# A change to a kernel

A Trainium2 kernel in raw Bass. Each change is traced through the code before it is run; then its result is given, and at the end why.

## The inputs

From the reference program:

~~~python
D_MODEL = 1024
BATCH = 1
SEQ = 1024
DEPTH = 1
GRID_W = 64
CTX_LEN = 256
N_BRANCH = 4
CONF_D = 512
CONF_K = 31
SSD_D = 768
SSD_HEADS = 12
SSD_HEAD_DIM = 64
SSD_GROUPS = 4
SSD_HPG = SSD_HEADS // SSD_GROUPS
SSD_STATE = 128
SSD_CONV_K = 3
SSD_CHUNK = 128
SSD_BC = SSD_GROUPS * SSD_STATE
SSD_XBC = SSD_D + 2 * SSD_BC
SSD_PROJ = SSD_D + SSD_XBC + 2 * SSD_HEADS
HY_D = 512
HY_ORDER = 2
HY_SHORT_K = 3
HY_EMB = 33
HY_BANDS = (HY_EMB - 1) // 2
HY_HID = 64
HY_N_FILT = HY_ORDER * 2 * HY_D
HY_MIN_DECAY = math.log(1e-2) / 1.5
HY_MAX_DECAY = math.log(1e-2) / 0.3
SC_D = 512
SC_K = 3
OFF_A = 0
OFF_B = OFF_A + 2 * CONF_D
OFF_C = OFF_B + SSD_PROJ
OFF_D = OFF_C + 3 * HY_D
OFF_G = OFF_D + 3 * SC_D
PROJ_TOTAL = OFF_G + N_BRANCH * D_MODEL
MOE_GROUPS = 4
MOE_EPG = 8
MOE_EXPERTS = MOE_GROUPS * MOE_EPG
MOE_TOP_K = 2
MOE_FF = 512
MOE_BLOCK = 128
DN_ALPHA = (2 * DEPTH) ** 0.25
DN_BETA = (8 * DEPTH) ** -0.25
LN_EPS = 1e-5
F32 = jnp.float32
~~~

The reference program's inputs, by name, type and shape:

~~~text
x: float32 [1, 1024, 1024]
c: float32 [1, 1024]
ctx: float32 [1, 256, 1024]
c_ctx: float32 [1024]
w_mod: float32 [1, 1024, 6144]
b_mod: float32 [1, 6144]
ln_g: float32 [1, 2, 1024]
ln_b: float32 [1, 2, 1024]
w_in: float32 [1, 1024, 10776]
conf_dw_w: float32 [1, 31, 512]
conf_dw_b: float32 [1, 512]
conf_ln_g: float32 [1, 512]
conf_ln_b: float32 [1, 512]
ssd_conv_w: float32 [1, 3, 1792]
ssd_conv_b: float32 [1, 1792]
ssd_a_log: float32 [1, 2, 12]
ssd_dt_bias: float32 [1, 2, 12]
ssd_d: float32 [1, 12]
ssd_norm_g: float32 [1, 768]
hy_short_w: float32 [1, 3, 1536]
hy_short_b: float32 [1, 1536]
hy_w1: float32 [1, 33, 64]
hy_b1: float32 [1, 64]
hy_w2: float32 [1, 64, 64]
hy_b2: float32 [1, 64]
hy_freq: float32 [1, 2, 64]
hy_w3: float32 [1, 64, 2048]
hy_bias: float32 [1, 2, 512]
sc_conv_w: float32 [1, 3, 512]
w_branch_a: float32 [1, 512, 1024]
w_branch_b: float32 [1, 768, 1024]
w_branch_c: float32 [1, 512, 1024]
w_branch_d: float32 [1, 512, 1024]
w_out: float32 [1, 1024, 1024]
rt_group_w: float32 [1, 1024, 4]
rt_group_b: float32 [1, 4]
rt_expert_w: float32 [1, 1024, 32]
rt_expert_b: float32 [1, 32]
ex_w_gate: float32 [1, 32, 1024, 512]
ex_w_up: float32 [1, 32, 1024, 512]
ex_w_down: float32 [1, 32, 512, 1024]
~~~

## The kernel

This version passes the check below. Parts that the changes do not touch are left out, as marked.

~~~python
import math
from dataclasses import dataclass
from contextlib import ExitStack, contextmanager
import numpy as np
import concourse.bass as bass
from concourse import mybir
F32 = mybir.dt.float32
F32R = mybir.dt.float32r
I32 = mybir.dt.int32
ALU = mybir.AluOpType
ACT = mybir.ActivationFunctionType
AX = mybir.AxisListType
# ... lines 13 to 26 left out
CHUNKS = T // P
# ... lines 28 to 171 left out
        before, steps = self.start, self.steps
# ... lines 173 to 295 left out
def stage_front(k, q_tok, scratch, base_at):
# ... lines 297 to 306 left out
    with k.stage("front") as (sb, sem):
# ... lines 308 to 368 left out
        with nc.Block() as block:
# ... lines 370 to 388 left out
            def _(pe):
# ... lines 390 to 450 left out
                def turn(m):
# ... lines 452 to 456 left out
                    for c in range(CHUNKS):
# ... lines 458 to 753 left out
SCRATCH = {
    "spectra": [UNITS, P, 2, RADIX, HALF_C],
    "xbc_chan": [2 * GROUPS, P, T],
    "xbc_tok": [CHUNKS + CTX_CHUNKS, P, SSD_D + GROUPS * P],
    "z_tok": [CHUNKS, P, SSD_D],
# ... lines 759 to 761 left out
    "cum_rows": [2, 2, CHUNKS * HEADS, P],
# ... lines 763 to 776 left out
def ssd_scan_stages(k, merged):
    with ExitStack() as ctx:
        sb = k.resident(ctx)
        n = CHUNKS + CTX_CHUNKS
# ... lines 781 to 783 left out
def stage_ssd(k, dt, scratch):
# ... lines 785 to 788 left out
    n_all = CHUNKS + CTX_CHUNKS
    H2, CUMS = 2 * HEADS, CHUNKS * HEADS
# ... lines 791 to 801 left out
    with k.stage("ssd") as (sb, sem):
# ... lines 803 to 854 left out
        def store_z(eng, m, done):
            t, at = turn_no(m), (m - 1 - convs) * P
            eng.wait_ge(turned_ready, reads_until(m) + 2)
            eng.dma_start(a["z_tok"][:, :, at:at + P].rearrange("c p m -> p c m"),
                          turned[:, t % 2, 0:CHUNKS, :]).then_inc(done, 16)
# ... lines 860 to 882 left out
        grown, summed, mixed, off_read, state_done, y_begun, y_done, scan_dve = (sem(x) for x in (
            "grown", "summed", "mixed", "off_read", "state_done", "y_begun", "y_done", "scan_dve"))
        state_first, out_first, skip_added = sem("state_first"), sem("out_first"), sem("skip_added")
        early = [(0, CHUNKS), (1, CHUNKS + 1), (0, CHUNKS + 1), (1, CHUNKS)] + [(0, c) for c in range(CHUNKS - 1)]
# ... lines 887 to 889 left out
        def chunk(n):
            return CHUNKS - 1 - n
# ... lines 892 to 924 left out
        with nc.Block() as block:
            @block.sync
            def _(sp):
# ... lines 928 to 936 left out
                for n in range(1, CHUNKS):
# ... lines 938 to 956 left out
            def _(pe):
# ... lines 958 to 1003 left out
                def turn_cumulative():
                    pe.wait_ge(turned_ready, reads_until(convs + 1))
                    for f in range(2):
                        mm = nc.tensor.transpose(ps[0:CUMS, 6, f * P:(f + 1) * P],
                                                 cum[:, f * CHUNKS // 2:(f + 1) * CHUNKS // 2, :, :].rearrange(
                                                     "p c d h -> p (c d h)"), k.const("ident"))
                    mm.then_inc(cum_turned, 1)
                def turn(m):
# ... lines 1012 to 1019 left out
                    for c in range(CHUNKS):
# ... lines 1021 to 1029 left out
                    pe.wait_ge(xend_ready, m + 1)
                    for g in range(GROUPS):
                        mm = nc.tensor.matmul(sums(g // 2)[:, (g % 2) * 192:(g % 2 + 1) * 192],
                                              b_tok[:, b, g * P:(g + 1) * P], xend[:, b, g * 192:(g + 1) * 192],
                                              start=True, stop=True)
                    mm.then_inc(state_mm, 1)
                def early_state(m):
                    if m:
                        pe.wait_ge(state_read, 2 * m)
                    pe.wait_ge(in_early[m % 2], 32 * (m // 2 + 1))
                    chunk_state(m, m % 2, early_sum)
                step_rows()
                for m in range(1, items):
                    project(m)
                    if m == 1:
                        turn_raw()
                    if m == turning + 2:
                        turn_cumulative()
                    for e in early_at(m)[:1]:
                        early_state(e)
                    if m >= 2 and turns(m - 1):
                        turn(m - 1)
                    for e in early_at(m)[1:]:
                        early_state(e)
                turn(items - 1)
                def segments(n, u):
                    at_bank = SEG[(6 * n + u) % 3]
                    if 6 * n + u >= 3:
                        pe.wait_ge(grown, 6 * n + u - 2)
                    quad, d = u // 2, u % 2
                    pe.wait_ge(in_rows[quad], 16 * (n + 1))
                    out = ps[:, at_bank, :].rearrange("p (h f t) -> p h f t", h=4, f=2)
                    given = rows[:, d, quad * QUAD:(quad + 1) * QUAD].rearrange("p (h f t) -> p h f t", h=4, f=2)
                    for f in range(2):
                        mm = nc.tensor.matmul(out[:, :, f, :], allowed(d, f), given[:, :, f, :], start=True, stop=True)
                    mm.then_inc(seg_mm, 1)
                def states_out(n, d):
                    b = n % 2
                    state = state_in(chunk(n)) if d == 0 else state_b[:, b, :]
                    for g in range(GROUPS):
                        mm = nc.tensor.matmul(ps[:, 5 + g // 2, (g % 2) * 192:(g % 2 + 1) * 192],
                                              c_chan[:, b, g, :], state[:, g * 192:(g + 1) * 192], start=True, stop=True)
                    mm.then_inc(off_mm, 1)
                def diagonal(n, q):
                    pe.wait_ge(mixed, 2 * n + q + 1)
                    pe.wait_ge(in_state[n % 2] if n else state_first, 32 * max((n + 1) // 2, 1))
                    for e in range(6):
                        h = 6 * q + e
                        mm = nc.tensor.matmul(ps[:, 3 + q, e * HD:(e + 1) * HD], grow_f[:, n % 2, h, :],
                                              xs[:, n % 2, h * HD:(h + 1) * HD], start=True, stop=True)
                    mm.then_inc(diag_mm, 1)
                def forward_out(n):
                    pe.wait_ge(in_out[n % 2] if n else out_first, 32 * max((n + 1) // 2, 1))
                    pe.wait_ge(state_done, n + 1)
                    states_out(n, 0)
                pe.wait_ge(rounded, 8)
                segments(0, 0)
                segments(0, 1)
                pe.wait_ge(turned_ready, reads_until(items - 1) + 2)
                segments(0, 2)
                forward_out(0)
                segments(0, 3)
                for n in range(CHUNKS):
                    b = n % 2
                    if n:
                        pe.wait_ge(mixed, 2 * n)
                    for g in range(GROUPS):
                        mm = nc.tensor.matmul(ps[:, 2, g * P:(g + 1) * P], b_chan[:, b, g, :], c_chan[:, b, g, :],
                                              start=True, stop=True)
                    mm.then_inc(cb_mm, 1)
                    segments(n, 4)
                    pe.wait_ge(off_read, 2 * n + 1)
                    states_out(n, 1)
                    segments(n, 5)
                    if n:
                        pe.wait_ge(y_done, n)
                    diagonal(n, 0)
                    pe.wait_ge(off_read, 2 * n + 2)
                    if n + 1 < CHUNKS:
                        pe.wait_ge(in_state[n % 2] if n else state_first, 32 * max((n + 1) // 2, 1))
# ... lines 1110 to 1119 stand in the diff
                    t = turn_no(m)
                    act.wait_ge(turned_mm, t + 1)
                    if t >= 2:
                        act.wait_ge(tok_out[t % 2], 16 * (t // 2))
                    for h in range(2):
                        nc.scalar.copy(turned[:, t % 2, 4 * h:4 * h + 4, :],
                                       ps[:, 6 + h, :].rearrange("p (c m) -> p c m", c=4)).then_inc(turned_ready, 1)
                    if with_ctx(m):
                        nc.scalar.copy(turned[:, t % 2, CHUNKS:, :],
                                       ps[:, banks(m) + 2, CTX:2 * CTX].rearrange("p (c m) -> p c m", c=CTX_CHUNKS)
                                       ).then_inc(turned_ready, 1)
                def free_shaped(m):
                    if m >= 3:
                        if turns(m - 2):
                            act.wait_ge(turned_mm, turn_no(m - 2) + 1)
                        if 6 < m - 2 <= convs:
                            b = (m - 2) % 2
                            act.wait_ge(chan_out[b], 16 * sum(q % 2 == b for q in range(7, m - 1)))
                for m in range(2):
                    split_weights(k, act, None, base, m, upper, cast, w_split)
                act.wait_ge(uc_in, 16)
                for kt in range(KT):
                    nc.scalar.activation(uc[:, kt, :], uc[:, kt, :], ACT.Identity, bias=k.mod[:, kt, 1:2],
                                         scale=k.mod[:, 8 + kt, 1:2]).then_inc(uc_shaped, 1)
                act.wait_ge(uc_shaped, KT)
                nc.scalar.copy(uc_upper[:, :, :], uc[:, :, :]).then_inc(uc_cast, 1)
                act.wait_ge(small_in, 32)
                nc.scalar.activation(a_log[:, :], a_log[:, :], ACT.Exp).then_inc(rate_ready, 1)
                act.wait_ge(abs_ready, 2)
                nc.scalar.activation(neg[:, :, :], neg[:, :, :], ACT.Exp).then_inc(exp_ready, 1)
                act.wait_ge(exp_ready, 1)
                nc.scalar.activation(neg[:, :, :], neg[:, :, :], ACT.Ln, bias=1.0).then_inc(ln_ready, 1)
                act.wait_ge(step_ready, 1)
                nc.scalar.activation(heads(log_step), heads(step), ACT.Ln).then_inc(log_step_ready, 1)
                for m in range(1, items):
                    act.wait_ge(ring.freed, ring.done(base + m - 1))
                    b0, b = banks(m), m % 2
                    both = ps[:, b0:b0 + 2, :].rearrange("p b n -> p (b n)")
                    if is_conv(m):
                        if m >= 3:
                            act.wait_ge(convolved, m - 2)
                        else:
                            act.wait_ge(dve, 1)
                        ins = nc.scalar.copy(line[:, b, 1:T + 1], both)
                        if with_ctx(m):
                            ins = nc.scalar.copy(line[:, b, ctx_at + 1:ctx_at + 1 + CTX], ps[:, b0 + 2, 0:CTX])
                        ins.then_inc(lined, 1)
                        if m + 2 < items:
                            split_weights(k, act, None, base, m + 1, upper, cast, w_split)
                        if m == 2:
                            act.wait_ge(cum_read, 3)
                            nc.scalar.activation(tmp[:, :, :], chunks_of(total_at), ACT.Exp).then_inc(act_done, 1)
                            nc.scalar.activation(heads(to_end), heads(to_end), ACT.Exp).then_inc(act_done, 1)
                            nc.scalar.activation(heads(dt["exp_cum"]), heads(cum), ACT.Exp).then_inc(act_done, 1)
                        if m >= 2 and turns(m - 1):
                            evacuate_turned(m - 1)
                        act.wait_ge(convolved, m)
                        free_shaped(m)
                        size = width if with_ctx(m) else T
                        nc.scalar.activation(shaped[:, b, 0:size], conv[:, b, 0:size], ACT.Silu,
                                             bias=k.col("ssd_conv_b", m - 1)).then_inc(shaped_ready, 1)
                    else:
                        free_shaped(m)
                        nc.scalar.activation(shaped_z[:, b, :], both, ACT.Silu).then_inc(shaped_ready, 1)
                        act.wait_ge(shaped_ready, m)
                        act.sem_inc(lined, 1)
                        if m + 2 < items:
                            split_weights(k, act, None, base, m + 1, upper, cast, w_split)
                        if turns(m - 1):
                            evacuate_turned(m - 1)
                nc.scalar.preload_act_table(ACT.Exp)
                evacuate_turned(items - 1)
                act.wait_ge(dt_ready, 1)
                def grow(n, u):
                    quad, d = u // 2, u % 2
                    act.wait_ge(seg_mm, 6 * n + u + 1)
                    if n == 0 and u == 5:
                        act.wait_ge(last_out, 32)
                    if n >= 2 and d == 0:
                        act.wait_ge(diag_mm, 2 * (n - 2) + min(quad, 1) + 1)
# ... lines 1200 to 1207 left out
                for n in range(CHUNKS):
# ... lines 1209 to 1211 left out
            def _(v):
# ... lines 1213 to 1224 left out
                ch.step(tt(tmp[:, 0:CHUNKS, :].rearrange("p (q c) j -> p q c j", c=2), raw_turned_at,
                           bias[:, :].unsqueeze(1).unsqueeze(1).broadcast_to([P, CHUNKS // 2, 2, H2]), ALU.add))
                ch.step(nc.vector.tensor_copy(tmp[:, CHUNKS:, :], raw_ctx_at[:, 1, :, :]))
                ch.wait()
                ch.step(tt(tmp[:, CHUNKS:, :], tmp[:, CHUNKS:, :], raw_ctx_at[:, 0, :, :], ALU.add))
                ch.wait()
                ch.step(tt(tmp[:, CHUNKS:, :], tmp[:, CHUNKS:, :],
# ... lines 1232 to 1259 left out
                def early_state(m):
# ... lines 1261 to 1263 left out
                    if d == 0 and c == CHUNKS // 2:
# ... lines 1265 to 1269 left out
                            nc.vector.tensor_copy(dst[:, h, :], early_sum(h)).then_inc(state_read, 1)
                        v.wait_ge(state_read, 2 * (m + 1))
                        return
                    old = state_b[:, 0, :] if d else state_in(c if c < CHUNKS else 0)
                    new = state_b[:, 0, :] if d else state_in(c + 1 if c < CHUNKS else 0)
                    sc.step(tt(by_head(new), by_head(old), per_head(at("total", c, d)), ALU.mult))
                    sc.wait()
                    v.wait_ge(state_mm, m + 1)
                    for h in range(2):
                        tt(as_halves(new)[:, h, :], as_halves(new)[:, h, :], early_sum(h), ALU.add).then_inc(state_read, 1)
                    v.wait_ge(state_read, 2 * (m + 1))
                def prepare():
                    v.wait_ge(rows_out, 32)
                    v.wait_ge(cum_turned, 1)
                    nc.vector.tensor_scalar(rows[0:P // 2, :, :].rearrange("p d (h t) -> p (d h) t", t=P),
                                            k.ones[0:P // 2, :].unsqueeze(1).broadcast_to([P // 2, 2 * HEADS, P]), 0.0,
                                            None, ALU.mult).then_inc(blank, 1)
                    nc.vector.tensor_scalar(rows[UNDER, :, :].rearrange("p d (h t) -> p (d h) t", t=P // 2),
                                            k.const("ident")[UNDER, UNDER].unsqueeze(1).broadcast_to(
                                                [P // 2, 4 * HEADS, P // 2]), -BIG, None, ALU.mult).then_inc(rounded, 1)
                    of_rows = allowed_at[0:P // 2, :, :, :].rearrange("p d f s -> p (d f) s")
                    nc.vector.tensor_scalar(of_rows, k.ones[0:P // 2, :].unsqueeze(1).broadcast_to([P // 2, 4, P]), 1.0,
                                            None, ALU.mult).then_inc(rounded, 1)
                    for d, inside in enumerate(("from", "upto")):
                        nc.vector.tensor_scalar(allowed(d, 1)[UNDER, :], k.const(inside)[UNDER, :], -1.0, 1.0,
                                                ALU.mult, ALU.add).then_inc(rounded, 1)
                        nc.vector.tensor_scalar(allowed(d, 0)[UNDER, 0:P // 2], k.const(inside)[UNDER, UNDER], -1.0, 1.0,
                                                ALU.mult, ALU.add).then_inc(rounded, 1)
                        nc.vector.tensor_scalar(allowed(d, 0)[UNDER, UNDER], k.ones[UNDER, 0:P // 2], 1.0 - d, None,
                                                ALU.mult).then_inc(rounded, 1)
                for m in range(1, items):
                    if is_conv(m):
                        convolve(m)
                    for e in early_at(m):
                        early_state(e)
                    if m == convs + 2:
                        prepare()
                    if m + 2 < items:
                        split_weights(k, None, v, base, m + 1, upper, cast, w_split)
                    if m == 1:
                        v.wait_ge(cum_mm, 1)
                        for d in range(2):
                            nc.vector.tensor_copy(cum[:, :, d, :], chunks_of(cum_at[d])).then_inc(cum_read, 1)
                        v.wait_ge(cum_read, 2)
                        tt(heads(to_end), chunks_of(total_at), heads(cum), ALU.subtract).then_inc(cum_read, 1)
                        v.wait_ge(log_step_ready, 1)
                        ch.step(tt(heads(dt["bias"]), heads(log_step), heads(cum), ALU.subtract))
                    if m == turning + 2:
                        v.wait_ge(cum_turned, 1)
                        turned_cum = ps[0:CUMS, 6, 0:2 * P].rearrange("p (f t) -> p f t", f=2)
                        nc.vector.tensor_copy(cum_up[:, :, :], turned_cum).then_inc(cum_split, 1)
                        v.wait_ge(cum_split, 1)
                        tt(cum_lo[:, :, :], turned_cum, cum_up[:, :, :].bitcast(F32), ALU.subtract).then_inc(cum_split, 1)
                    if m == 3:
                        v.wait_ge(act_done, 3)
                        ch.step(tt(heads(dt["dt_to_end"]), heads(to_end), heads(step), ALU.mult))
                        ch.step(nc.vector.tensor_copy(heads(dt["total"]), tmp[:, :, :]))
                        ch.wait()
                        v.sem_inc(dt_ready, 1)
                v.sem_inc(state_done, 1)
                def mix(n, q):
                    mine = grow_f[:, n % 2, 6 * q:6 * q + 6, :]
                    v.wait_ge(grown, 6 * n + 4 + 2 * q)
                    tt(mine, mine, grow_b[:, 6 * q:6 * q + 6, :], ALU.add).then_inc(summed, 1)
                    v.wait_ge(summed, 2 * n + q + 1)
                    v.wait_ge(cb_mm, n + 1)
                    by_group = mine.rearrange("p (g e) t -> p g e t", g=2)
                    scores = ps[:, 2, 2 * q * P:2 * (q + 1) * P].rearrange("p (g t) -> p g t", g=2)
                    tt(by_group, by_group, scores.unsqueeze(2).broadcast_to([P, 2, HPG, P]),
                       ALU.mult).then_inc(mixed, 1)
                def take_off(n, d, dst):
                    v.wait_ge(off_mm, 2 * n + d + 1)
                    grown_by = at("exp_cum", chunk(n), d).rearrange("p (b h) -> p b h", b=2).unsqueeze(3)
                    tt(dst.rearrange("p (b h e) -> p b h e", b=2, e=HD),
                       halves(5).rearrange("p b (h e) -> p b h e", e=HD),
                       grown_by.broadcast_to([P, 2, 6, HD]), ALU.mult).then_inc(off_read, 1)
                def take_diagonal(n):
                    yc = state_in(chunk(n))
                    v.wait_ge(diag_mm, 2 * n + 2)
                    tt(as_halves(yc), as_halves(yc), halves(3), ALU.add).then_inc(y_done, 1)
                for n in range(CHUNKS):
                    c, m = chunk(n), FIRST + n
# ... lines 1352 to 1361 stand in the diff
                    v.wait_ge(off_read, 2 * n + 2)
                    v.wait_ge(skip_ready, n + 1)
                    tt(off[:, :], off[:, :], skip[:, :], ALU.add).then_inc(skip_added, 1)
# ... lines 1365 to 1375 stand in the diff
            @block.gpsimd
            def _(pool):
                def ending(b, c, d):
                    nc.gpsimd.tensor_tensor(by_head(xend[:, b, :]), by_head(xs[:, b, :]),
                                            per_head(at("dt_to_end", c, d)), ALU.mult).then_inc(xend_ready, 1)
                def load_rows(n, q):
                    if n:
                        pool.wait_ge(seg_mm, 6 * (n - 1) + 2 * q + 2)
                    part = slice(q * QUAD, (q + 1) * QUAD)
                    pool.dma_start(rows[0:2, :, part], by_chunk[:, chunk(n), :, part]).then_inc(in_rows[q], 16)
                def early_ready(m):
                    for e in early_at(m):
                        if e >= 2:
                            pool.wait_ge(state_mm, e - 1)
                        load_state(pool, e % 2, early[e][1], in_early[e % 2])
                    for e in early_at(m):
                        pool.wait_ge(in_early[e % 2], 32 * (e // 2 + 1))
                        ending(e % 2, early[e][1], early[e][0])
                for m in range(1, items - 2):
                    if 6 < m <= convs:
                        pool.wait_ge(shaped_ready, m)
                        pool.dma_start(a["xbc_chan"][m - 7], shaped[:, m % 2, 0:T]).then_inc(chan_out[m % 2], 16)
                    if m == turning + 3:
                        pool.wait_ge(cum_split, 2)
                        for piece, src in enumerate((cum_up, cum_lo)):
                            pool.dma_start(a["cum_rows"][piece].rearrange("f r t -> r f t"),
                                           src[:, :, :].bitcast(F32)).then_inc(rows_out, 16)
                    if with_ctx(m):
                        t = turn_no(m)
                        pool.wait_ge(turned_ready, reads_until(m) + 3)
                        pool.dma_start(a["xbc_tok"][:, :, (m - 1) * P:m * P].rearrange("c p m -> p c m"),
                                       turned[:, t % 2, :, :]).then_inc(tok_out[t % 2], 16)
                    elif convs < m < items - 2:
                        early_ready(m + 1)
                        store_z(pool, m, tok_out[turn_no(m) % 2])
                    if m == turning + 3:
                        pool.wait_ge(dt_ready, 1)
                        for b in range(2):
                            pool.wait_ge(tok_out[b], 16 * (turning // 2))
                        early_ready(convs + 1)
                    if m == convs + 1:
                        chan_done(pool)
                        load_out(pool, 0, out_first)
                        pool.wait_ge(blank, 1)
                        for q in range(3):
                            load_rows(0, q)
                early_ready(items - 1)
                pool.wait_ge(state_mm, FIRST)
                load_state(pool, 0, chunk(0), state_first)
                for n in range(CHUNKS):
                    if n + 1 < CHUNKS:
                        load_rows(n + 1, 0)
                        load_rows(n + 1, 1)
                    pool.wait_ge(in_state[n % 2] if n else state_first, 32 * max((n + 1) // 2, 1))
                    if n:
                        pool.wait_ge(skip_added, n)
                    else:
                        pool.wait_ge(d_in, 16)
                        pool.wait_ge(last_out, 32)
                    nc.gpsimd.tensor_tensor(by_head(skip[:, :]), by_head(xs[:, n % 2, :]), per_head(d_row[:, :]),
                                            ALU.mult).then_inc(skip_ready, 1)
                    if n + 1 < CHUNKS:
                        pool.wait_ge(state_mm, max(last_early(n % 2) + 1, FIRST + n - 1 if n >= 2 else 0))
                        ending(n % 2, chunk(n), 1)
                        load_rows(n + 1, 2)
@dataclass
class Part:
    pool: object
    tensor: object
    scalar: object
    vector: object
    first: object
    free: object
    done: object
    taken: object
def merge_part(k, name, sem, upper, y_upper, gates, prod, yT, yT_rest, kt, merged, norm=None, late=None, kept=0):
    nc, ring, ps, a = k.nc, k.ring, k.ps, k.a
    first, gated_tiles = prod is None, KT - kept
    base = ring.claim(KT + gated_tiles)
    gate_ready, prod_ready = sem(f"{name}_gate_ready"), sem(f"{name}_prod_ready")
# ... lines 1456 to 1655 left out
def stage_mixers(k, y_cT, y_cT_rest, merged):
# ... lines 1657 to 1661 left out
    with k.stage("mix") as (sb, sem):
# ... lines 1663 to 2276 left out
        own, miss, cand, before, top = (rt[n] for n in ("own", "miss", "cand", "before", "top"))
# ... lines 2278 to 2286 left out
        which, every, count, over, extra, shift = (rt[n] for n in (
            "which", "every", "count", "over", "extra", "shift"))
# ... lines 2289 to 2487 left out
                    return nc.tensor.matmul(where, k.const("before"), chosen[:, lo:hi, :].rearrange("p t e -> p (t e)"),
                                            start=False, stop=True)
# ... lines 2490 to 2945 left out
~~~

## The check

Each version is built for the chip and then run in the instruction-level simulator with its race detector on. The run must end, and the outputs must be finite and agree with the reference within bounds. A version can fail by a data race, a semaphore race, a deadlock, NaN or inf, wrong values, a read of memory that it has not written, or a refusal by the build. The simulator fills memory that was never written with NaN and refuses most reads of bytes that still belong to an earlier tile.

## Change 1, to the kernel above

~~~diff
--- before.py
+++ after.py
@@ -1110,10 +1110,11 @@
                         chunk_state(FIRST + n, n % 2, lambda h: ps[:, 5 + h, 0:half])
                         for u in range(3):
                             segments(n + 1, u)
-                        forward_out(n + 1)
                     if n + 1 < CHUNKS:
                         segments(n + 1, 3)
                     diagonal(n, 1)
+                    if n + 1 < CHUNKS:
+                        forward_out(n + 1)
             @block.scalar
             def _(act):
                 def evacuate_turned(m):
@@ -1352,10 +1353,10 @@
                     if n + 1 < CHUNKS:
                         sc.step(tt(by_head(state_b[:, (n + 1) % 2, :]), by_head(state_b[:, n % 2, :]),
                                    per_head(at("total", c, 1)), ALU.mult))
+                    if n:
+                        take_diagonal(n - 1)
                     take_off(n, 0, state_in(c))
                     mix(n, 0)
-                    if n:
-                        take_diagonal(n - 1)
                     if n == 0:
                         v.wait_ge(last_out, 32)
                     take_off(n, 1, off[:, :])
@@ -1365,11 +1366,11 @@
                     v.wait_ge(skip_added, n + 1)
                     tt(state_in(c), state_in(c), off[:, :], ALU.add).then_inc(y_begun, 1)
                     v.wait_ge(y_begun, n + 1)
+                    mix(n, 1)
                     if n + 1 < CHUNKS:
                         v.wait_ge(state_mm, m + 1)
                         after = as_halves(state_b[:, (n + 1) % 2, :])
                         tt(after, after, halves(5), ALU.add).then_inc(state_done, 1)
-                    mix(n, 1)
                     sc.wait()
                 take_diagonal(CHUNKS - 1)
                 v.wait_ge(y_done, CHUNKS)
~~~

### Trace

1. Hunks in order.
 - PE: `forward_out(n + 1)` moves from after `segments(n + 1, 0..2)` to after `diagonal(n, 1)`. It touches banks 5 and 6, `off_mm`, `in_out`, `state_done`.
 - DVE: `take_diagonal(n - 1)` moves ahead of `take_off(n, 0, ...)` and `mix(n, 0)`. It touches banks 3 and 4, `state_in(chunk(n-1))`, `diag_mm`, `y_done`.
 - DVE: `mix(n, 1)` moves ahead of the `state_b` update. It touches `grow_f`, `grow_b`, bank 2, `summed`, `mixed`, against banks 5 and 6, `state_b[(n+1)%2]`, `state_done`.

2. Can the PE move deadlock? At n=0, `diagonal(0, 1)` waits `mixed >= 2`, which is `mix(0, 1)` on DVE. That needs `grown >= 6` and `cb_mm >= 1`. `segments(0, 5)` precedes `diagonal(0, 1)` and `forward_out(1)` on PE, so ACT can reach grow(0,5) by the printed waits. `forward_out(1)` then waits `state_done >= 2`: the initial `sem_inc` gives 1 and DVE's update gives the second. The update needs `state_mm >= FIRST + 1`, from `chunk_state(FIRST)`, which PE issues before `diagonal(0, 1)`. There is no cycle. At n=7 `forward_out` is skipped, as before.

3. Do banks 5 and 6 still hand over cleanly? `chunk_state(FIRST + n)` comes after `off_read >= 2n+2`. `forward_out(n+1)` overwrites the banks after `state_done >= n+2`, which the reading instruction itself increments. `states_out(n+1, 1)` waits `off_read >= 2n+3`. All three writes are ordered against the DVE reads.

4. Is `take_diagonal(n-1)` safe earlier? At n=1 it waits `diag_mm >= 2`, after `diagonal(0, 1)`. PE no longer needs anything from DVE's trip 1 to get there, because `mixed >= 2` came in trip 0. It reads `state_in(chunk(0))`, whose addition was followed by `v.wait_ge(y_begun, n + 1)` in trip 0. PE's next write of bank 3 waits `y_done >= 1`, and bank 4 follows it in PE order. `take_off(1, 0)` writes `state_in(chunk(1))`, a different slot. At n=7 the closing `take_diagonal(CHUNKS - 1)` is unchanged.

5. Is `mix(n, 1)` safe earlier? Its own chain is unchanged: `v.wait_ge(summed, 2 * n + q + 1)` separates the sum from the product, and `cb_mm` guards bank 2. The next cb matmul waits `mixed >= 2(n+1)`. Its operands are sound.

6. What did `mix(n, 1)` stand between? Formerly the trip's end was `tt(after, after, halves(5), ALU.add).then_inc(state_done, 1)`, then `mix(n, 1)`, then `sc.wait()`. The mix contains an instruction incrementing `summed` and a wait for it. That sum was issued after the update on DVE, so its completion covered the update in the in-order queue.

7. Now the update is DVE's last instruction of the trip. For n=0 it writes `state_b[:, 1, :]`. What follows is `sc.wait()`, then `c, m = chunk(n), FIRST + n` for n=1, then at once `sc.step(tt(by_head(state_b[:, 0, :]), by_head(state_b[:, 1, :]), ...))`. This reads what the update has just written. Could `sc.wait()` cover it? The update is a plain `tt` whose increment goes to `state_done`; only the multiplication at the trip's head goes through `sc.step`. The chain's definition is left out, but the update is not handed to it. No printed DVE line waits on `state_done`; its printed waiter is PE's `forward_out`.

8. Does DVE's queue order close this? The Trainium skill's VectorE page says the per-op drain does not make a same-engine read-after-write safe, and that a semaphore or an intervening DVE op is what removes the stale read. Here neither stands between the two instructions. The printed code follows the same discipline elsewhere: `v.wait_ge(y_begun, n + 1)`, `v.wait_ge(summed, ...)`, `v.wait_ge(state_read, 2 * (m + 1))`.

9. Repetition: for n=3, the update writes `state_b[:, 0, :]` and trip 4's step reads it. Trip 6's update writes `state_b[:, 1, :]`, but trip 7 skips the step. So the pair n to n+1 is unordered for n=0 to 5.

10. Weighing: PE and DVE have no cycle in the printed waits, and the PSUM banks stay ordered. The removed separation between the `state_b` update and the next trip's multiplication is met on the first crossing, on every schedule. The forecast is a data race on `state_b`, reported by the detector before any value comparison.

Verdict before the run: it fails with a data race (chance of passing: 8 in 100).

### Result

The version failed with a data race.

~~~text
RaceCondition: Single-core race (core 0)
READ(ssd_state_b_3197) without proper synchronization with prior op WRITE(ssd_state_b_3197) which is DVE instruction #484, but this READ is only synchronized with DVE instructions through #482.
Prior Instruction I-6295 : DVE TensorTensor wait:S[ssd_state_mm]>=12 out=[dt.float32@ssd_state_b_3197_set+768:[[1536, 128], [1, 768]]] in=[dt.float32@ssd_state_b_3197_set+768:[[1536, 128], [1, 768]], dt.float32@ps_set+2560:[[4096, 128], [512, 2], [1, 384]]] op=AluOpType.add  update:S[ssd_state_done]++1
Current Instruction I-6297 : DVE TensorTensor wait:S[ssd_scan_dve]>=10 out=[dt.float32@ssd_state_b_3197_set:[[1536, 128], [1, 768]]] in=[dt.float32@ssd_state_b_3197_set+768:[[1536, 128], [1, 768]], dt.float32@sb_dt_total_set+156:[[240, 128], [1, 12], [0, 64]]] op=AluOpType.mult  update:S[ssd_scan_dve]++1
~~~

## Trying a fix

Step 7 found it. I-6295 (#484) is trip 0's update of `state_b[:, 1, :]`, offset 768; I-6297 is trip 1's multiplication, covered only through #482, the sum in `mix(0, 1)`. A DVE wait on `state_done` at n + 2 after the update supplies completion and keeps the new order.

~~~diff
--- before.py
+++ after.py
@@ -1372,4 +1372,5 @@
                         after = as_halves(state_b[:, (n + 1) % 2, :])
                         tt(after, after, halves(5), ALU.add).then_inc(state_done, 1)
+                        v.wait_ge(state_done, n + 2)
                     sc.wait()
                 take_diagonal(CHUNKS - 1)
~~~

The initial `sem_inc` gives one and trips 0 to n give n + 1 more, so n + 2 is reached exactly by the update just issued, on DVE alone; no cycle arises. Each later increment is also ordered after this wait, which suits the wait in `forward_out`. The remaining risk is a second fault in the moved lines or in the left-out loads and `grow` waits; the printed handovers of banks, `grow_f` and `state_in` hold. Chance of passing: 88 in 100.

The patched version passed the check.

The run confirms that `v.wait_ge(state_done, n + 2)` orders each update before the next trip's multiplication; the patched version was not run on a chip. The patch cures the fault and keeps all three moves. In trip 6 no DVE reader of `state_b` needs the wait, since trip 7 skips the step. The head of the next trip, before `sc.step`, would serve too, with count n + 1. No hunk was tested alone.

## Why change 1 failed

The Trainium skill's VectorE page says the drain does not make a same-engine read-after-write safe; a DVE read of what an earlier DVE instruction wrote needs a wait that covers the write, or an explicit drain, between the two. Before the change, `v.wait_ge(summed, 2 * n + q + 1)` in `mix(n, 1)` waited for an instruction behind the update and so covered it. With neither here, nothing guarantees the order on a chip; whether this read, which runs over the whole of `state_b[:, 1, :]`, would come out stale is not shown.

The trace in hindsight. The forecast was right, by the right cause. Steps 6 to 8 decided it. The count in step 9, n=0 to 5, holds: trips 1 to 6 run the step, and trip 7 skips it. Step 7 rested on the left-out chain definition behind `sc.wait()`; the message settles that doubt, since the read's own wait is on the chain's semaphore and does not cover the update. The patched version keeps the move of `forward_out` and the earlier `take_diagonal` and passes the simulator with them, as steps 2 to 4 argued.

To carry over. When a DVE instruction is moved behind a block that contains a semaphore wait, check whether that wait was what completed the moved write before its next DVE reader, and name the semaphore that now does so.
